# A change to a kernel

A Trainium2 kernel in raw Bass. Each change is traced through the code before it is run; then its result is given, and at the end why.

## The inputs

From the reference program:

~~~python
D_MODEL = 1024
BATCH = 1
SEQ = 256
DEPTH = 1
CHUNK = 64
Q_BLOCK = 128
SB_HEAD_DIM = 64
SB_HEADS = (D_MODEL // 2) // SB_HEAD_DIM
SB_WIDTH = SB_HEADS * SB_HEAD_DIM
GLA_HEADS = 4
GLA_DV = (D_MODEL // 2) // GLA_HEADS
GLA_DK = GLA_DV // 2
GLA_VWIDTH = GLA_HEADS * GLA_DV
GLA_KWIDTH = GLA_HEADS * GLA_DK
GLA_GATE_RANK = 16
GLA_TAU = 16.0
MIX_WIDTH = SB_WIDTH + GLA_VWIDTH
D_FF = 2816
CONV_WIDTH = 3
N_MOD = 6
EPS = 1e-6
IN_SPLITS = (SB_WIDTH, SB_WIDTH, SB_WIDTH,
             GLA_KWIDTH, GLA_KWIDTH, GLA_VWIDTH,
             GLA_VWIDTH, GLA_GATE_RANK)
IN_WIDTH = sum(IN_SPLITS)
DEPTH_2 = 2
N_A = DEPTH_2 // 2
N_B = DEPTH_2 - N_A
N_MEM = 256
HEAD_DIM = 64
RWKV_HEADS = 12
RWKV_DIM = RWKV_HEADS * HEAD_DIM
MEM_HEADS = 4
MEM_DIM = MEM_HEADS * HEAD_DIM
MIX_WIDTH_2 = RWKV_DIM + MEM_DIM
DECAY_LORA = 64
AAA_LORA = 64
MV_LORA = 32
GATE_LORA = 128
RWKV_IN = 3 * RWKV_DIM + DECAY_LORA + AAA_LORA + GATE_LORA
A_IN = RWKV_IN + MEM_DIM
MLA_HEADS = 12
def setup_inputs(seed=0):
    out = dict(first_inputs(seed))
    for name, value in second_inputs(seed + 1).items():
        if name != "x":
            out[name + "_2"] = value
    return out
def setup_inputs(seed=0):
    import zlib
    import numpy as np
    out = dict(_drawn_inputs(seed))
    spreads = {}
    factors = {'g_gla_out': 4.715,
     'g_norm2': 2.838,
     'b_conv': 5.502,
     'mem_norm_g_2': 8.0,
     'a_decay_up_2': 3.223,
     'a_lnx_g_2': 5.925,
     'a_lnx_b_2': 4.498,
     'a_norm2_g_2': 3.463,
     'kv_norm_g_2': 8.0,
     'kv_latent_g_2': 8.0,
     'b_norm1_g_2': 8.0,
     'b_q_norm_g_2': 8.0,
     'b_norm2_g_2': 4.748,
     'final_norm_g_2': 2.854}
    for name, (base, spread) in spreads.items():
        noise = np.random.default_rng([zlib.crc32(name.encode()), seed]).standard_normal(out[name].shape)
        drawn = base * np.exp(spread * noise) if base else spread * noise
        out[name] = __import__('jax').numpy.asarray(drawn.astype(out[name].dtype))
    for name, factor in factors.items():
        out[name] = (out[name] * factor).astype(out[name].dtype)
    return out
~~~

## The kernel

This version passes the check below. Parts that the changes do not touch are left out, as marked.

~~~python
import itertools
import math
from contextlib import ExitStack
import numpy as np
import concourse.bass as bass
from concourse import mybir
F = mybir.dt.float32
R = mybir.dt.float32r
I32 = mybir.dt.int32
ALU = mybir.AluOpType
ACT = mybir.ActivationFunctionType
AX = mybir.AxisListType.X
P = 128
T = 256
# ... lines 15 to 17 left out
NSPLIT = 3
# ... lines 19 to 50 left out
def constants():
# ... lines 52 to 72 left out
    half = 16
    inv = (np.float32(10000.0) ** (-np.arange(half, dtype=np.float32) / np.float32(half))).astype(np.float32)
# ... lines 75 to 112 left out
class Sig:
    def __init__(self, sem, step=1):
        self.sem, self.step, self.now, self.value, self.final = sem, step, 0, {}, False
    def tick(self, key):
        self.now += self.step
        assert self.value.setdefault(key, self.now) == self.now, key
        return self.sem, self.step
    def at(self, key):
        return self.sem, self.value[key] if self.final else self.value.get(key, 1)
# ... lines 122 to 131 left out
MUL, ADD, SUB, MAX, MIN = ALU.mult, ALU.add, ALU.subtract, ALU.max, ALU.min
def build(nc, A, outs):
    ctx = ExitStack()
    with ctx:
        sigs = []
        def sig(name, step=1):
            s = Sig(ctx.enter_context(nc.semaphore(name)), step)
            sigs.append(s)
            return s
        def sb(name, shape, dt=F, scope=ctx, side=None):
            return scope.enter_context(nc.sbuf_tensor(name, shape, dt, side=side))
        d_par, d_con0, d_con, d_x = (sig(f"landed_{n}", 16) for n in ("par", "con0", "con", "x"))
        d_mem, d_wfg = [sig(f"landed_mem{i}", 16) for i in range(4)], sig("landed_wfg", 16)
        d_mkv0 = [sig(f"landed_mkv0_{i}", 16) for i in range(4)]
        d_mkv = [sig(f"landed_mkv{i}", 16) for i in range(1, 4)]
        d_up, d_pos, d_out = (sig(f"landed_{n}", 16) for n in ("up", "pos", "out"))
        d_raw = [sig(f"landed_raw{i}", 16) for i in range(NRAW)]
        hi_made, lo_made = sig("w_hi_made"), sig("w_lo_made")
        chunk_done = sig("chunk_multiplied")
        mkv_done = sig("memory_chunk_multiplied")
        ada_done = sig("ada_chunk_scaled")
        evac_a, evac_v = sig("evacuated_by_act"), sig("evacuated_by_dve")
        h_hi_made, h_lo_made = sig("h_hi_made"), sig("h_lo_made")
        x_made = sig("x_made")
        sq_a, sq_v = sig("square_by_act"), sig("square_added_by_dve")
        rs_p, rs_a = sig("mean_by_pe"), sig("rs_by_act")
        ub_v = sig("scaled_by_dve")
        misc_pool, misc_a, misc_v = sig("const_by_pool"), sig("const_by_act"), sig("const_by_dve")
        ada_p = sig("ada_summed_by_pe")
        mod_v, mod_a = sig("mod_by_dve"), sig("mod_by_act")
        sb_p, sb_a, sb_v = sig("stick_by_pe"), sig("stick_by_act"), sig("stick_by_dve")
        gla_p, gla_a, gla_v = sig("gla_by_pe"), sig("gla_by_act"), sig("gla_by_dve")
        mem_a = sig("mem_by_act")
        up_a, up_v, m_hi_a, m_lo_v = sig("up_by_act"), sig("up_by_dve"), sig("m_hi_made"), sig("m_lo_made")
        down_p = sig("down_by_pe")
        in_a, in_v = sig("rwkv_in_by_act"), sig("rwkv_in_by_dve")
        fr_p, fr_a, fr_v = sig("front_by_pe"), sig("front_by_act"), sig("front_by_dve")
        bk_p, bk_a, bk_v = sig("back_by_pe"), sig("back_by_act"), sig("back_by_dve")
        at_p, at_a, at_v = sig("att_by_pe"), sig("att_by_act"), sig("att_by_dve")
        b_p, b_a, b_v = sig("mla_by_pe"), sig("mla_by_act"), sig("mla_by_dve")
        rope_a, rope_v = sig("rope_by_act"), sig("rope_by_dve")
        vec = sb("vec", [P, NVEC])
        con = sb("con", [P, NCON])
        raw = [sb(f"raw{i}", [P, SLOT]) for i in range(NRAW)]
        sb("pad_low", [P, 32])
        split = []
        for i, n in enumerate((0, 0, 0, 32, 32, 0)):
            if n:
                sb(f"pad_w{i}", [P, n])
            split.append(sb(f"whi{i}" if i < NSPLIT else f"wlo{i - NSPLIT}", [P, SLOT], R))
        hi_s, lo_s = split[0:NSPLIT], split[NSPLIT:2 * NSPLIT]
        X = sb("X", [P, 8, T])
# ... lines 184 to 188 left out
        h_hi = sb("h_hi", [P, 8, T], R, hx, "right")
        h_lo = sb("h_lo", [P, 8, T], R, hx, "right")
        ub = sb("ub", [P, 8, T])
        rs_t = sb("rs_t", [P, T])
        ssb = sb("ssb", [P, 3, T])
        adac = sb("adac", [P, 2, 2, P])
        masks = sb("masks", [P, 7, P], R)
# ... lines 196 to 208 left out
        bank = [two_banks[i // 2][:, 512 * (i % 2):512 * (i % 2) + 512] for i in range(8)]
# ... lines 210 to 217 left out
        def v2(b, n=2):
            return b[:, :].rearrange("p (a t) -> p a t", a=n)
# ... lines 220 to 225 left out
        def sp_chunk(sp, n):
            name, i = order[n]
            w = CHUNKS[name][1]
            if n >= NRAW:
                m = n - NRAW
                if order[m][0] == "ada":
                    sp.wait_ge(*ada_done.at(order[m][1]))
                else:
                    sp.wait_ge(*lo_made.at(split_k[order[m]]))
            sp.dma_start(raw[n % NRAW][:, 0:w], A[name][i]).then_inc(*d_raw[n % NRAW].tick(n))
# ... lines 236 to 241 left out
        def act_split(act, k):
# ... lines 243 to 249 left out
            if order[n] in ROTARY:
                for to, of in TWICE:
                    x = act.activation(by_128(hi_s[k % NSPLIT])[:, :, to], by_96(raw[n % NRAW])[:, :, of], ACT.Copy)
# ... lines 253 to 255 left out
        def dve_split(dve, k):
# ... lines 257 to 262 left out
            if order[n] in ROTARY:
                for to, of in TWICE:
                    x = dve.tensor_tensor(by_128(lo_s[s])[:, :, to], by_96(raw[n % NRAW])[:, :, of],
# ... lines 266 to 270 left out
        def pe_chunk(pe, name, i, b, xhi, xlo, nk, m=P, per=2, tok_major=False, first=None,
                     by_tile=(), run=8, beside=None):
            k = split_k[name, i]
            hi, lo = hi_s[k % NSPLIT], lo_s[k % NSPLIT]
# ... lines 275 to 277 left out
            if by_tile:
                for o, (n, kt) in enumerate(by_tile):
                    a, x = (lo if n == 1 else hi), (xlo if n == 2 else xhi)
# ... lines 281 to 284 left out
                    for j in range(n_j):
                        sp = o == len(by_tile) - 1 and j == n_j - 1
                        i_ = pe.matmul(b[0:m, j * T:(j + 1) * T], a[:, kt * step + j * m:kt * step + j * m + m],
                                       x[:, kt, :], start=o == 0 and j == 0, stop=sp)
                        if sp:
# ... lines 290 to 293 left out
            for n, (a, x) in enumerate(((hi, xhi), (lo, xhi), (hi, xlo))):
# ... lines 295 to 311 left out
                for j in range(n_j):
                    for kt in range(nk):
                        if first is not None and j == 0 and n != 1:
                            first(pe, n, kt)
                        st = n == 0 and j == 0 and kt == 0
                        sp = n == 2 and j == n_j - 1 and kt == nk - 1
                        if tok_major:
                            i_ = pe.matmul(b[:, j * m:(j + 1) * m], x[:, kt, j * P:j * P + P],
                                           a[:, kt * step:kt * step + m], start=st, stop=sp)
# ... lines 321 to 329 left out
        def done_at(name, i):
            return chunk_done.at(split_k[name, i])
# ... lines 332 to 339 left out
        def dve_square(dve, tag, kt):
            if 1 <= kt <= 6:
# ... lines 342 to 344 left out
                dve.tensor_tensor(ssb[:, 0, :], ssb[:, 0, :], ssb[:, 1, :], ADD).then_inc(*sq_v.tick((tag, kt)))
        def x2_buffer(j):
            return ub[:, j, :]
        def act_square_x2(act, kt):
# ... lines 349 to 351 left out
            act.activation(x2_buffer(j), X[:, kt, :], ACT.Square, scale=V("g_final", kt)).then_inc(*sq_a.tick(("x2", kt)))
        def dve_square_x2(dve, kt):
            if 1 <= kt <= 6:
# ... lines 355 to 357 left out
                dve.tensor_tensor(x2_buffer(0), x2_buffer(0), x2_buffer(1), ADD).then_inc(*sq_v.tick(("x2", kt)))
# ... lines 359 to 382 left out
        def dve_scale(dve, tag, kt, src, gains, rs):
            dve.scalar_tensor_tensor(out=ub[:, kt, :], in0=src[:, kt, :], scalar=gains[:, kt:kt + 1], in1=rs,
                                     op0=MUL, op1=MUL).then_inc(*ub_v.tick((tag, kt)))
        def act_shift(act, tag, shift):
            for kt in range(8):
                act.wait_ge(*ub_v.at((tag, kt)))
# ... lines 389 to 457 left out
        def dve_ada(dve, i):
# ... lines 459 to 488 left out
            dve.tensor_tensor(z[0], z[0], z[1], ADD).then_inc(*ada_done.tick(i))
# ... lines 490 to 499 left out
        def dve_mod(dve, o, n, plus, key):
# ... lines 501 to 505 left out
            x.then_inc(*mod_v.tick(key))
# ... lines 507 to 518 left out
        def dve_square8(dve, tag):
            q = squares[tag]
            dve.wait_ge(*sq_a.at((tag, 1)))
            dve.tensor_tensor(q[:, 0:4, :], q[:, 0:4, :], q[:, 4:8, :], ADD).then_inc(*sq_v.tick((tag, 0)))
            dve.wait_ge(*sq_v.at((tag, 0)))
            dve.tensor_tensor(q[:, 0:2, :], q[:, 0:2, :], q[:, 2:4, :], ADD).then_inc(*sq_v.tick((tag, 1)))
# ... lines 525 to 536 left out
        def pe_mkv(pe, c):
            w, b = mkv_w[c], bank[c % 2]
            if c == 0:
                turns = [(j, 2 * part + kt) for part in range(4) for j in range(2) for kt in range(2)]
            else:
                pe.wait_ge(*d_mkv[c - 1].at(0))
                turns = itertools.product(range(2), range(8))
# ... lines 544 to 560 left out
        def act_evac1(act, c):
            name, i = ONE[c]
            b = bank[c % 2]
            if name == "w_in" and i >= 10:
                g = gg[:, 2 * (i - 10):2 * (i - 10) + 2, :]
                act.wait_ge(*done_one(c))
                act.activation(g, v2(b), ACT.Exp, scale=-1.0).then_inc(*evac_a.tick((name, i, "exp")))
# ... lines 568 to 570 left out
                act.activation(g, g, ACT.Exp, scale=-1.0).then_inc(*evac_a.tick((name, i, "sig")))
# ... lines 572 to 592 left out
            act.activation(to, v2(b), ACT.Copy, scale=scale).then_inc(*evac_a.tick((name, i)))
        def dve_evac1(dve, c):
# ... lines 595 to 599 left out
            if name[:3] == "mkv":
                dve.wait_ge(*rs_a.at("mem"))
                to = mkA if name == "mkv_a" else mkB
                dve.tensor_tensor(to[:, :, :], v2(b), bc(rs_m, 2, T), MUL).then_inc(*evac_v.tick((name, i)))
            elif name == "w_gf":
                dve.tensor_copy(gf, b[0:16, 0:T]).then_inc(*evac_v.tick((name, i)))
            elif i == 7:
                dve.tensor_copy(gk[:, :, :], v2(b)).then_inc(*evac_v.tick((name, i)))
            else:
                g = gg[:, 2 * (i - 10):2 * (i - 10) + 2, :]
                dve.wait_ge(*evac_a.at((name, i, "sig")))
                dve.tensor_tensor(g, v2(b), g, MUL).then_inc(*evac_v.tick((name, i)))
# ... lines 612 to 656 left out
        def dve_z(dve, p):
            s = p % NW
            dve.wait_ge(*sb_a.at(("ln", p)))
            dve.scalar_tensor_tensor(out=sW[s][:, :, :], in0=zpair(p), scalar=0.0, in1=sW[s][:, :, :], op0=MAX,
                                     op1=ADD).then_inc(*sb_v.tick(("max", p)))
# ... lines 662 to 694 left out
        def dve_gate(dve):
            dve.wait_ge(*gla_p.at("gate"))
            for j in range(2):
                dve.tensor_scalar(g1[:, j, :], GA[:, j * T:j * T + T], V("b_fg2", j), None,
                                  ADD).then_inc(*gla_v.tick(("bias", j)))
# ... lines 700 to 709 left out
        def dve_scan(dve):
# ... lines 711 to 715 left out
            dve.tensor_tensor_scan(g2f, rmask[:, 0:512], g1f, 0.0, MUL, ADD).then_inc(*gla_v.tick("cum"))
# ... lines 717 to 751 left out
        def dve_kv(dve, p):
# ... lines 753 to 755 left out
            for c in range(4):
                src = (GA, GB)[c % 2][:, (c // 2) * 256:(c // 2) * 256 + 256]
                if c == 0:
                    dve.tensor_copy(S1[:, p, 0, :], src).then_inc(*gla_v.tick(("S", p, 0)))
                else:
                    dve.wait_ge(*gla_v.at(("S", p, c - 1)))
                    dve.scalar_tensor_tensor(out=S1[:, p, c, :], in0=S1[:, p, c - 1, :],
                                             scalar=gdec[:, p * 4 + c:p * 4 + c + 1], in1=src, op0=MUL,
                                             op1=ADD).then_inc(*gla_v.tick(("S", p, c)))
# ... lines 765 to 775 left out
        def dve_go(dve, par):
            dve.wait_ge(*gla_a.at(("sq", par)))
            dve.tensor_copy(og[:, par:4:2, :], v2((GA, GB)[par])).then_inc(*gla_v.tick(("og", par)))
        gsq = [g2, g1]
        def act_gsq(act, par):
            act.wait_ge(*gla_p.at("o"))
            act.activation(gsq[par][:, :, :], v2((GA, GB)[par]), ACT.Square).then_inc(*gla_a.tick(("sq", par)))
# ... lines 783 to 787 left out
        def act_grs(act, par):
            g = gsq[par][:, :, :]
            act.wait_ge(*gla_p.at(("sq", par)))
            act.activation(g, v2((GA, GB)[par]), ACT.Ln, bias=C("eps"), scale=1.0 / 128).then_inc(*gla_a.tick(("ln", par)))
# ... lines 792 to 828 left out
        def act_one(act):
# ... lines 830 to 845 left out
            act.wait_ge(*ub_v.at(("n1", 4)))
# ... lines 847 to 893 left out
        def dve_one(dve):
# ... lines 895 to 903 left out
            for kt in range(0, 8, 4):
                dve.tensor_tensor(ub[:, kt:kt + 4, :], X[:, kt:kt + 4, :], bc(rs_t[:, :], 4, T),
                                  MUL).then_inc(*ub_v.tick(("n1", kt)))
# ... lines 907 to 918 left out
            for kt in range(8):
# ... lines 920 to 922 left out
                dve.tensor_scalar(ub[:, kt, :], ub[:, kt, :], mod[:, 8 + kt:9 + kt], mod[:, kt:kt + 1], MUL,
                                  ADD).then_inc(*ub_v.tick(("h1", kt)))
                dve.wait_ge(*ub_v.at(("h1", kt)))
# ... lines 926 to 1051 left out
        GATE1, GATE2 = mod[:, 16:24], mod[:, 40:48]
# ... lines 1053 to 1065 left out
        def act_residual(act, name, then=None):
            for i in range(4):
                if i == 0 and name == "w_out":
                    act.wait_ge(*ada_p.at(17))
                if i == 3 and then is not None:
                    act.wait_ge(*done_at(name, 3))
                    for kt in range(8):
                        act_gain1(act, then[0], kt, X, then[1], x_made.at((name, kt)))
                for f in (2 * i, 2 * i + 1):
                    act.wait_ge(*x_made.at((name, f)))
                    act_square(act, name, f, X[:, f, :])
                if i < 3 or then is not None:
                    act_split(act, split_k[name, i] + 3)
        def act_residual_a(act):
            def squares(*fs):
                for f in fs:
                    act.wait_ge(*x_made.at(("a_out", f)))
                    act_square(act, "a_out", f, X[:, f, :])
# ... lines 1084 to 1087 left out
            act.wait_ge(*done_at("a_out", 3))
            for kt in range(8):
                act_gain1(act, "nf2", kt, X, V("a_g2", 0, 8), x_made.at(("a_out", kt)))
            squares(4, 5, 6, 7)
            act_split(act, split_k["a_out", 3] + 3)
        def dve_residual_a(dve):
            def tiles(i):
                dve.wait_ge(*done_at("a_out", i))
                for j in range(2):
                    f = 2 * i + j
                    dve.tensor_tensor(X[:, f, :], res_bank("a_out", i)[:, j * T:j * T + T], X[:, f, :],
                                      ADD).then_inc(*x_made.tick(("a_out", f)))
# ... lines 1100 to 1108 left out
            for kt in range(8):
                dve_gain1(dve, "nf2", kt, X, V("a_g2", 0, 8))
# ... lines 1111 to 1113 left out
        def dve_residual(dve, name, then=None):
            for i in range(4):
                dve.wait_ge(*done_at(name, i))
                for j in range(2):
                    f = 2 * i + j
                    src = res_bank(name, i)[:, j * T:j * T + T]
                    if name == "w_out":
                        dve.scalar_tensor_tensor(out=X[:, f, :], in0=src, scalar=GATE1[:, f:f + 1], in1=X[:, f, :],
                                                 op0=MUL, op1=ADD).then_inc(*x_made.tick((name, f)))
                    else:
                        dve.tensor_tensor(X[:, f, :], src, X[:, f, :], ADD).then_inc(*x_made.tick((name, f)))
                if i == 3 and then is not None:
                    for kt in range(8):
                        dve_gain1(dve, then[0], kt, X, then[1])
# ... lines 1128 to 1131 left out
                if name == "w_out" and i == 3:
                    dve_split(dve, split_k[name, 2] + 3)
                    return
                if name != "w_out" or i != 2:
                    dve_split(dve, split_k[name, i] + 3)
                else:
                    dve.wait_ge(*ada_p.at(19))
                    dve_mod(dve, 32, 8, True, "scale2")
                    dve_mod(dve, 24, 8, False, "shift2")
                    dve.wait_ge(*mod_v.at("scale2"))
                    dve.tensor_tensor(mod[:, 32:40], mod[:, 32:40], V("g_norm2", 0, 8), MUL).then_inc(*mod_v.tick("gain2"))
                    dve.wait_ge(*mod_v.at("gain2"))
        wait_bank = {"w_out": lambda pe, i: (wait_evac1(pe, N1 - 4 + i) if i > 1 else pe.wait_ge(*sb_a.at(("w", 2))))}
# ... lines 1145 to 1152 stand in the diff
        DOWN = {"w_up": "w_down", "a_gu": "a_down", "b_gu": "b_down"}
        BEFORE = {"w_up": "w_out", "a_gu": "a_out", "b_gu": "b_out"}
        GAIN = {"a_gu": "a_g2", "b_gu": "b_g2"}
        def pe_ffn(pe, tag, up):
            before = BEFORE[up]
            if up == "w_up":
                pe_spin(pe, bank[5], 3)
                pe_mean(pe, before, bank[4])
                pe_spin(pe, bank[5], 4)
            for i in range(22):
                b = bank[i % 4]
                if i < 4:
                    r = RBANK.get(before, (0, 1, 2, 3)).index(i)
                    pe.wait_ge(*x_made.at((before, 2 * r + 1)))
                elif up == "w_up":
# ... lines 1168 to 1173 left out
                    pe_ada(pe, 19 + i // 4)
                if i == 0 and up != "w_up":
                    pe_mean(pe, before, bank[4])
            down = DOWN[up]
            for f in range(8):
                b = bank[4 + f % 4]
                if f >= 4:
                    pe.wait_ge(*x_made.at(("down" + tag, f - 4)))
                elif f == 0:
                    pe.wait_ge(*rs_a.at(before))
                elif f == 3 and up == "w_up":
                    pe.wait_ge(*mod_v.at("gate2"))
                for half in range(2):
# ... lines 1187 to 1207 stand in the diff
            before = BEFORE[up]
            if up == "w_up":
                act_rs(act, before, bank[4])
                act_shift(act, "n" + tag, mod[:, 24:32])
                act_split(act, split_k["w_out", 3] + 3)
            for i in range(24):
                if i < 22:
                    b, z = bank[i % 4], u[i % NU]
                    if up == "w_up":
                        act.wait_ge(*done_at(up, i))
                        if i >= NU:
                            act.wait_ge(*m_lo_v.at((tag, i - NU)))
                        for j in range(2):
# ... lines 1221 to 1233 left out
                if i >= 2:
# ... lines 1235 to 1237 left out
                    act.activation(m_hi[:, i - 2, :], u[(i - 2) % NU][:, 0, :], ACT.Copy).then_inc(*m_hi_a.tick((tag, i - 2)))
            down = DOWN[up]
            for f in range(8):
                for half in range(2):
                    act_split(act, split_k[down, 2 * f + half] + 3)
                if then is not None:
                    if f == 0:
                        act.wait_ge(*done_at(up, 21))
                        if tag == "f1":
                            act.wait_ge(*misc_v.at("g12"))
                    act_gain1(act, then[0], f, X, then[1], x_made.at(("down" + tag, f)))
                act.wait_ge(*x_made.at(("down" + tag, f)))
                act_square(act, "down" + tag, f, X[:, f, :])
                if tag == "f1":
                    act_square_x2(act, f)
        def dve_ffn(dve, tag, up, then=None):
            before = BEFORE[up]
            if up == "w_up":
                dve.wait_ge(*rs_a.at(before))
                for kt in range(8):
                    dve_scale(dve, "n" + tag, kt, X, mod[:, 32:40], rs_t[:, :])
                dve_shift(dve, "n" + tag, mod[:, 24:32])
                dve_split(dve, split_k["w_out", 3] + 3)
            for i in range(24):
                if i < 22:
                    b, z = bank[i % 4], u[i % NU]
                    if up == "w_up":
                        for j in (1, 0):
                            f = i + 22 * j
                            dve.wait_ge(*up_a.at((tag, "tap2", i, j)))
                            dve.scalar_tensor_tensor(out=z[:, j, 1:T], in0=b[:, j * T:j * T + T - 1],
                                                     scalar=V("w_conv1", f), in1=z[:, j, 1:T], op0=MUL,
                                                     op1=ADD).then_inc(*up_v.tick((tag, "tap1", i, j)))
                        for j in (1, 0):
                            f = i + 22 * j
                            dve.wait_ge(*up_v.at((tag, "tap1", i, j)))
                            x = dve.scalar_tensor_tensor(out=z[:, j, 2:T], in0=b[:, j * T:j * T + T - 2],
                                                         scalar=V("w_conv0", f), in1=z[:, j, 2:T], op0=MUL, op1=ADD)
                        x.then_inc(*up_v.tick((tag, "tap0", i)))
                    else:
                        dve.wait_ge(*done_at(up, i))
                        if i == 0:
                            dve.wait_ge(*rs_a.at(before))
                        dve.tensor_tensor(z[:, 1, :], b[:, 0:T], rs_t[:, :], MUL).then_inc(*up_v.tick((tag, "rs", i)))
# ... lines 1282 to 1286 left out
                        dve.tensor_tensor(g12[:, :], V("g_final", 0, 8), V("a_g1", 0, 8), MUL).then_inc(*misc_v.tick("g12"))
                        dve_mod(dve, 40, 8, True, "gate2")
                        dve.wait_ge(*mod_v.at("gate2"))
                        dve.wait_ge(*misc_v.at("g12"))
                if 1 <= i < 23:
                    z, b = u[(i - 1) % NU], bank[(i - 1) % 4]
                    dve.wait_ge(*up_a.at((tag, "silu", i - 1)))
                    other = z[:, 0, :] if up == "w_up" else b[:, T:2 * T]
                    dve.tensor_tensor(z[:, 0, :], other, z[:, 1, :], MUL).then_inc(*up_v.tick((tag, "mul", i - 1)))
                if i >= 2:
                    dve.wait_ge(*m_hi_a.at((tag, i - 2)))
                    dve.tensor_tensor(m_lo[:, i - 2, :], u[(i - 2) % NU][:, 0, :], m_hi[:, i - 2, :].bitcast(F),
                                      SUB).then_inc(*m_lo_v.tick((tag, i - 2)))
            down = DOWN[up]
            for f in range(8):
                b = bank[4 + f % 4]
                dve_split(dve, split_k[down, 2 * f] + 3)
# ... lines 1304 to 1313 stand in the diff
                    dve_gain1(dve, then[0], f, X, then[1])
                dve_split(dve, split_k[down, 2 * f + 1] + 3)
                if then is not None and f < 7:
                    dve_gain1(dve, then[0], f, X, then[1])
                dve_square(dve, "down" + tag, f)
                if tag == "f1":
                    dve_square_x2(dve, f)
        class Head:
            def __init__(self, key, S, cp, st, rows):
                self.key, self.S, self.cp, self.rows, self.n = key, S, cp, rows, rows[1].stop
                self.mx, self.sums, self.inv = st[:, 0:2], st[:, 2:4], st[:, 4:6]
        ALL_KEYS, CAUSAL = (slice(0, 256), slice(256, 512)), (slice(0, 128), slice(128, 384))
        def qk_mem(q, mk, h):
            r0 = 64 * (h % 2)
            return q[r0:r0 + 64, h // 2, :], mk[r0:r0 + 64, h // 2, :]
        def pe_scores_mem(pe, hd, q, k):
            a, b = hd.rows
            pe.matmul(hd.S[:, a], q[:, 0:P], k, start=True, stop=False)
            pe.matmul(hd.S[:, b], q[:, P:T], k, start=False, stop=True).then_inc(*at_p.tick((hd.key, "s")))
        def dve_maxima(dve, hd):
            dve.wait_ge(*at_p.at((hd.key, "s")))
            for j, w in enumerate(hd.rows):
                x = dve.reduce_max(hd.mx[:, j:j + 1], hd.S[:, w], AX, negate=True)
            x.then_inc(*at_v.tick((hd.key, "max")))
        def act_weights(act, hd, before=None):
            act.wait_ge(*at_v.at((hd.key, "max")))
            if before is not None:
                act.wait_ge(*at_p.at((before.key, "o")))
# ... lines 1342 to 1344 left out
            x.then_inc(*at_a.tick((hd.key, "p")))
        def dve_normed(dve, hd):
            dve.wait_ge(*at_a.at((hd.key, "p")))
            dve.reciprocal(hd.inv, hd.sums).then_inc(*at_v.tick((hd.key, "inv")))
            dve.wait_ge(*at_v.at((hd.key, "inv")))
            for j, w in enumerate(hd.rows):
                x = dve.tensor_scalar(hd.cp[:, w], hd.cp[:, w], hd.inv[:, j:j + 1], None, MUL)
            x.then_inc(*at_v.tick((hd.key, "norm")))
        def pe_turn_q(pe, hd):
            pe.wait_ge(*at_v.at((hd.key, "norm")))
# ... lines 1355 to 1362 left out
            x.then_inc(*at_p.tick((hd.key, "t")))
        def act_turned(act, hd):
            act.wait_ge(*at_p.at((hd.key, "t")))
            act.activation(hd.cp[:, 0:hd.n], hd.S[:, 0:hd.n], ACT.Copy).then_inc(*at_a.tick((hd.key, "t")))
        def pe_weighted(pe, hd, o, v):
            rest = o if hd.rows is ALL_KEYS else o[:, P:T]
            pe.matmul(o, v[:, 0, :], hd.cp[:, 0:T], start=True, stop=False)
            pe.matmul(rest, v[:, 1, :], hd.cp[:, T:hd.n], start=False, stop=True).then_inc(*at_p.tick((hd.key, "o")))
# ... lines 1371 to 1429 left out
        def sp_up(sp):
            sp.wait_ge(*x_made.at(("downf1", 7)))
            sp.dma_start(upda[:, :], A["up_da"]).then_inc(*d_up.tick("da"))
            sp.dma_start(upg[:, :], A["up_g"]).then_inc(*d_up.tick("g"))
# ... lines 1434 to 1437 left out
        def dve_ain(dve, n):
            i = A_IN[n]
            b = ABANK[n]
            dve.wait_ge(*done_at("a_in", n))
            if i == 10:
                dve.scalar_tensor_tensor(out=qm[:, :, :], in0=v2(b), scalar=0.125, in1=bc(rs_t[:, :], 2, T), op0=MUL,
# ... lines 1444 to 1447 left out
            dve.tensor_tensor(ssb[:, 0:2, :], v2(b), bc(rs_t[:, :], 2, T), MUL).then_inc(*in_v.tick(("z", n)))
# ... lines 1449 to 1456 left out
        def act_lora(act):
# ... lines 1458 to 1460 left out
            act.activation(lo2[:, 1, :], lo2[:, 1, :], ACT.Sigmoid).then_inc(*in_a.tick("sig"))
        def dve_shift_token(dve, n):
# ... lines 1463 to 1465 left out
            for j in range(2):
# ... lines 1467 to 1469 left out
                dve.scalar_tensor_tensor(out=o[:, 1:T], in0=ssb[:, j, 0:T - 1], scalar=V("mu", f), in1=o[:, 1:T],
                                         op0=MUL, op1=ADD).then_inc(*in_v.tick(("p", i, j)))
# ... lines 1472 to 1481 left out
        def pe_front(pe, q, s):
            at, rt, b, k, v, t, sg, cu = front_of(q)
            if s == "up":
                pe.wait_ge(*in_a.at("sig"))
# ... lines 1486 to 1507 left out
        def act_front(act, q, s):
# ... lines 1509 to 1548 left out
            if s == "norm":
                act.wait_ge(*fr_p.at((q, "sq")))
                act.activation(t, v2(FA), ACT.Ln, bias=C("tiny")).then_inc(*fr_a.tick((q, "ln")))
# ... lines 1552 to 1625 left out
        def pe_back(pe, q, s):
# ... lines 1627 to 1630 left out
            X, E, XV, Re = blocks(at), blocks(k), blocks(b), k
# ... lines 1632 to 1774 left out
        def act_back(act, q, s):
# ... lines 1776 to 1798 left out
            if s == "N1":
                act.wait_ge(*bk_p.at((q, s)))
                act.activation(b, v2(A[:, 0:512]), ACT.Ln, bias=C("lnx_eps"), scale=1.0 / 64).then_inc(*bk_a.tick((q, "ln")))
                act.wait_ge(*bk_a.at((q, "ln")))
                act.activation(b, b, ACT.Exp, scale=-0.5).then_inc(*bk_a.tick((q, s)))
        def dve_back(dve, q, s):
# ... lines 1805 to 1807 left out
            X = blocks(at)
# ... lines 1809 to 1815 left out
            if s == "D":
                dve.wait_ge(*bk_v.at((q, "lv1")))
                dve.tensor_tensor(D, D, bc(C("id64"), 8, CH), ADD).then_inc(*bk_v.tick((q, s)))
# ... lines 1819 to 1825 left out
            if s[0] == "a":
                dve.wait_ge(*bk_p.at((q, s)))
                dve.tensor_tensor(eight(X), halves_of(A), mask8(LEVELS[int(s[1])]), MUL).then_inc(*bk_v.tick((q, s)))
            if s[0] == "b":
                dve.wait_ge(*bk_p.at((q, s)))
                dve.tensor_tensor(in_turn(D), halves_of(B), in_turn(D), ADD).then_inc(*bk_v.tick((q, s)))
# ... lines 1832 to 1834 left out
            if s == "X3":
                dve.wait_ge(*bk_p.at((q, s)))
                dve.tensor_tensor(by_parity(k), halves_of(A), by_parity(rt), ADD).then_inc(*bk_v.tick((q, s)))
            if s == "X4":
# ... lines 1839 to 1845 left out
                dve.tensor_tensor(QT.rearrange("p (c j) f -> p c j f", j=2),
                                  two[:, :, 256:384].rearrange("p c (j f) -> p c j f", f=CH),
                                  C("id64").rearrange("p (c j f) -> p c j f", c=1, j=1).to_broadcast([P, 2, 2, CH]),
                                  ADD).then_inc(*bk_v.tick((q, s)))
# ... lines 1850 to 1857 left out
            if s == "N0":
                dve.wait_ge(*bk_p.at((q, s)))
                dve.scalar_tensor_tensor(out=rt, in0=v2(B[:, 0:512]), scalar=-1.0 / 64, in1=rt, op0=MUL,
                                         op1=ADD).then_inc(*bk_v.tick((q, s)))
            if s == "N1":
# ... lines 1863 to 1866 left out
                for j in range(2):
                    n = 2 * q + j
                    dve.scalar_tensor_tensor(out=rt[:, j, :], in0=rt[:, j, :], scalar=V("lnx_g", n), in1=t[:, j, :],
                                             op0=MUL, op1=ADD).then_inc(*bk_v.tick((q, "bonus", j)))
                dve.wait_ge(*bk_v.at((q, "bonus", 1)))
                dve.wait_ge(*bk_p.at((q, "gate")))
                dve.tensor_tensor(rt, rt, v2(B[:, 512:1024]), MUL).then_inc(*bk_v.tick((q, "N2")))
        def pe_mem(pe, h, phase):
            hd = headsA[h]
            if phase == "scores":
                if h < 2:
                    pe.wait_ge(*in_v.at(("z", 0)))
                else:
                    pe.wait_ge(*at_a.at((headsA[h - 2].key, "t")))
# ... lines 1881 to 1883 left out
            else:
                pe.wait_ge(*at_a.at((hd.key, "t")))
# ... lines 1886 to 1893 left out
        def act_mem_pair(act, z):
            act.wait_ge(*at_p.at((headsA[2 * z + 1].key, "o")))
# ... lines 1896 to 2185 left out
        def dve_a(dve):
# ... lines 2187 to 2194 left out
            def root():
                dve.wait_ge(*rs_a.at("x2"))
                dve.tensor_tensor(rs_t[:, :], rs1, rs2, MUL).then_inc(*in_v.tick("rs"))
# ... lines 2198 to 2219 left out
            dve.tensor_scalar(oma[:, :], V("k_a", 0, 6), -1.0, 1.0, MUL, ADD).then_inc(*misc_v.tick("oma"))
# ... lines 2221 to 2363 left out
        turns = sb("turns", [P, T], F, sc)
# ... lines 2365 to 2380 left out
        def sp_pos(sp):
            sp.wait_ge(*x_made.at(("downf2", 7)))
            sp.dma_start(posi[:, :], A["pos"].partition_broadcast(P)).then_inc(*d_pos.tick(0))
# ... lines 2384 to 2386 left out
        def pe_scores(pe, s):
            hd = headsB[s]
            if s >= 3:
                pe.wait_ge(*at_a.at((headsB[s - 3].key, "t")))
# ... lines 2391 to 2401 left out
            pe.matmul(hd.S[:, 0:384], M_ID, M_IL, start=False, stop=True).then_inc(*at_p.tick((hd.key, "s")))
        def pe_values(pe, s):
            hd = headsB[s]
            pe.wait_ge(*at_a.at((hd.key, "t")))
# ... lines 2406 to 2412 left out
        def act_mix_b(act, n):
            f = tile_b(n)
            act.wait_ge(*at_p.at((("B", 2 * n + 1), "o")))
            act.wait_ge(*done_at("kv_down", 1))
# ... lines 2417 to 2422 left out
        def dve_angle(dve):
# ... lines 2424 to 2428 left out
            dve.tensor_scalar(turns[:, :], posf[:, :], C("per"), C("turn"), MUL, ADD).then_inc(*rope_v.tick("turns"))
            dve.wait_ge(*rope_v.at("turns"))
            dve.tensor_scalar(turns[:, :], turns[:, :], MAGIC, None, ADD).then_inc(*rope_v.tick("up"))
            dve.wait_ge(*rope_v.at("up"))
            dve.tensor_scalar(turns[:, :], turns[:, :], MAGIC, None, SUB).then_inc(*rope_v.tick("whole"))
        def dve_reduced(dve):
            dve.wait_ge(*rope_v.at("whole"))
            for n, part in enumerate((PI_A, PI_B, PI_C)):
                dve.scalar_tensor_tensor(out=posf[:, :], in0=turns[:, :], scalar=-part, in1=posf[:, :], op0=MUL,
                                         op1=ADD).then_inc(*rope_v.tick(("less", n)))
                dve.wait_ge(*rope_v.at(("less", n)))
            dve.tensor_scalar(posf[:, :], posf[:, :], C("phase"), None, ADD).then_inc(*rope_v.tick("phase"))
# ... lines 2441 to 2446 left out
        def dve_table(dve):
            dve.wait_ge(*rope_a.at("sin"))
            dve.tensor_scalar(qtab[ROPE, :], ktab[ROPE, :], QK_SCALE, None, MUL)
            dve.tensor_scalar(qtab[0:64, :], ktab[0:64, :], 0.0, QK_SCALE, MUL, ADD).then_inc(*rope_v.tick("table"))
# ... lines 2451 to 2478 left out
        def dve_scaled(dve, tag):
            n, o, _ = LAT[tag]
            dve.wait_ge(*rs_a.at(tag))
            for j in range(n):
                dve.scalar_tensor_tensor(out=ub[:, o + j, :], in0=ct[:, j, :],
                                         scalar=V("lat_g" if tag == "lat" else "qn_g", j), in1=rs_l[:, :], op0=MUL,
                                         op1=MUL).then_inc(*ub_v.tick((tag, j)))
        def act_part(act, tag):
            n, o, _ = LAT[tag]
            for j in range(n):
                act.wait_ge(*ub_v.at((tag, j)))
                act.activation(c_hi[:, o + j, :], ub[:, o + j, :], ACT.Copy).then_inc(*b_a.tick((tag, "hi", j)))
        def dve_part(dve, tag):
            n, o, _ = LAT[tag]
            for j in range(n):
                dve.wait_ge(*b_a.at((tag, "hi", j)))
                dve.tensor_tensor(c_lo[:, o + j, :], ub[:, o + j, :], c_hi[:, o + j, :].bitcast(F),
                                  SUB).then_inc(*b_v.tick((tag, "lo", j)))
        def wait_c(tag):
            def first(pe, n, kt):
                if n == 0:
                    pe.wait_ge(*b_a.at((tag, "hi", kt)))
                else:
                    pe.wait_ge(*b_v.at((tag, "lo", kt)))
            return first
        def act_bevac(act, c):
            name, i = BCH[c]
            b = BBANK[c]
            act.wait_ge(*done_at(name, i))
# ... lines 2508 to 2512 left out
        def dve_bevac(dve, c):
            name, i = BCH[c]
            b = BBANK[c]
            dve.wait_ge(*done_at(name, i))
            if c < 5:
                dve.wait_ge(*rs_a.at("downf2"))
            if c == 0:
                dve.tensor_tensor(ct[:, 0:2, :], v2(b), bc(rs_t[:, :], 2, T), MUL).then_inc(*b_v.tick(("evac", c)))
            elif c == 1:
                dve.tensor_tensor(kr[ROPE, :], b[ROPE, 0:T], rs_t[ROPE, :], MUL).then_inc(*b_v.tick(("evac", c)))
# ... lines 2523 to 2528 left out
            elif name == "b_in":
                dve.tensor_tensor(ct[:, 2 * i - 2:2 * i, :], v2(b), bc(rs_t[:, :], 2, T), MUL).then_inc(*b_v.tick(("evac", c)))
            else:
                dve.wait_ge(*rope_v.at("table"))
                dve.tensor_tensor(qc[:, 2 * i:2 * i + 2, :], v2(b), bc(qtab[:, :], 2, T), MUL).then_inc(*b_v.tick(("evac", c)))
# ... lines 2534 to 2653 left out
        def act_b(act):
            def gain():
                act.wait_ge(*done_at("a_down", 15))
# ... lines 2657 to 2876 left out
        def sp_mkv(sp, c):
            name, i = ONE[c]
            sp.dma_start(mkv_w[c], A[name][i]).then_inc(*d_mkv[c - 1].tick(0))
        def sp_program(sp):
            sp.dma_start(vec[:, :], A["vecs"]).then_inc(*d_par.tick(0))
            for n in range(len(order)):
                if n == 0:
                    for h in range(4):
                        t2, c2 = slice(2 * h, 2 * h + 2), slice(512 * h, 512 * h + 512)
                        sp.dma_start(mem[:, t2, :], A["memT"][:, t2, :]).then_inc(*d_mem[h].tick(0))
                        sp.dma_start(mkv_w[0][:, c2], A["mkv_a"][0][:, c2]).then_inc(*d_mkv0[h].tick(0))
                if n == 2:
                    sp.dma_start(con[:, 0:NFIRST], A["cons"][:, 0:NFIRST]).then_inc(*d_con0.tick(0))
                    sp_mkv(sp, 1)
                    sp.dma_start(X[:, :, :], A["xT"]).then_inc(*d_x.tick(0))
# ... lines 2892 to 2895 left out
                if order[n] == WHEN_CON:
                    sp.dma_start(con[:, NFIRST:NCON], A["cons"][:, NFIRST:NCON]).then_inc(*d_con.tick(0))
                    sp.dma_start(wfg[:, :], A["w_fg2"]).then_inc(*d_wfg.tick(0))
# ... lines 2899 to 2903 left out
            for j in range(4):
                sp.wait_ge(*x_made.at(("out", 2 * j + 1)))
                sp.dma_start(outs[:, 2 * j:2 * j + 2, :], X[:, 2 * j:2 * j + 2, :]).then_inc(*d_out.tick(j))
            sp.wait_ge(*d_out.at(3))
# ... lines 2908 to 3031 left out
~~~

## The check

Each version is built for the chip and then run in the instruction-level simulator with its race detector on. The run must end, and the outputs must be finite and agree with the reference within bounds. A version can fail by a data race, a semaphore race, a deadlock, NaN or inf, wrong values, a read of memory that it has not written, or a refusal by the build. The simulator fills memory that was never written with NaN and refuses most reads of bytes that still belong to an earlier tile.

## Change 1, to the kernel above

~~~diff
--- before.py
+++ after.py
@@ -1145,8 +1145,8 @@
         mix_of = {"w_out": (mm_hi, mm_lo)}
         sc.close()
         s2 = ExitStack()
-        m_hi = sb("m_hi", [P, 22, T], R, s2)
-        m_lo = sb("m_lo", [P, 22, T], R, s2)
+        gated = sb("gated", [P, 2, 22, T], R, s2)
+        m_hi, m_lo = gated[:, 0, :, :], gated[:, 1, :, :]
         NU = 4
         u = [sb(f"u{i}", [P, 2, T], F, s2) for i in range(NU)]
         s2.close()
@@ -1187,21 +1187,26 @@
                     k = split_k[down, 2 * f + half]
                     hi, lo = hi_s[k % NSPLIT], lo_s[k % NSPLIT]
                     pe.wait_ge(*hi_made.at(k))
-                    if f == 0 and half == 1:
-                        turns = [(n, kt) for kt in range(11) for n in range(3)]
+                    if f == 0:
+                        turns = [(n, kt) for kt in range(11) for n in range(2)]
+                    elif f < 7:
+                        turns = [(n, kt) for n in range(2) for kt in range(11)]
                     else:
                         turns = [(n, kt) for n in range(3) for kt in range(11)]
                     for o, (n, kt) in enumerate(turns):
-                        a, x = (lo if n == 1 else hi), (m_lo if n == 2 else m_hi)
+                        g = 11 * half + kt
+                        w = (lo if n == 1 else hi)[:, kt * P:kt * P + P]
                         if n == 1:
                             pe.wait_ge(*lo_made.at(k))
                         if f == 0 and n == 0:
-                            pe.wait_ge(*m_hi_a.at((tag, 11 * half + kt)))
-                        if f == 0 and n == 2:
-                            pe.wait_ge(*m_lo_v.at((tag, 11 * half + kt)))
+                            pe.wait_ge(*m_hi_a.at((tag, g)))
+                            pe.wait_ge(*m_lo_v.at((tag, g)))
                         last = o == len(turns) - 1
-                        x_ = pe.matmul(b[:, 0:T], a[:, kt * P:kt * P + P], x[:, 11 * half + kt, :],
-                                       start=half == 0 and o == 0, stop=half == 1 and last)
+                        st, sp = half == 0 and o == 0, half == 1 and last
+                        if f < 7 and n == 0:
+                            x_ = pe.matmul(v2(b), w, gated[:, :, g, :], start=st, stop=False)
+                        else:
+                            x_ = pe.matmul(b[:, 0:T], w, (m_lo if n == 2 else m_hi)[:, g, :], start=st, stop=sp)
                         if last:
                             x_.then_inc(*chunk_done.tick(k))
         def act_ffn(act, tag, up, then=None):
@@ -1304,10 +1309,21 @@
                 dve.wait_ge(*done_at(down, 2 * f + 1))
                 key = ("down" + tag, f)
                 if up == "w_up":
+                    if f < 7:
+                        dve.scalar_tensor_tensor(out=X[:, f, :], in0=b[:, T:2 * T], scalar=GATE2[:, f:f + 1],
+                                                 in1=X[:, f, :], op0=MUL, op1=ADD).then_inc(*ub_v.tick(key))
+                        dve.wait_ge(*ub_v.at(key))
                     dve.scalar_tensor_tensor(out=X[:, f, :], in0=b[:, 0:T], scalar=GATE2[:, f:f + 1], in1=X[:, f, :],
                                              op0=MUL, op1=ADD).then_inc(*x_made.tick(key))
                 else:
-                    dve.tensor_tensor(ub[:, f, :], b[:, 0:T], rs_t[:, :], MUL).then_inc(*ub_v.tick(key))
+                    of = b[:, 0:T]
+                    if f < 7:
+                        of = ub[:, f, :]
+                        dve.tensor_copy(of, b[:, T:2 * T]).then_inc(*ub_v.tick((key, "low")))
+                        dve.wait_ge(*ub_v.at((key, "low")))
+                        dve.tensor_tensor(of, b[:, 0:T], of, ADD).then_inc(*ub_v.tick((key, "sum")))
+                        dve.wait_ge(*ub_v.at((key, "sum")))
+                    dve.tensor_tensor(ub[:, f, :], of, rs_t[:, :], MUL).then_inc(*ub_v.tick(key))
                     dve.wait_ge(*ub_v.at(key))
                     dve.tensor_tensor(X[:, f, :], ub[:, f, :], X[:, f, :], ADD).then_inc(*x_made.tick(key))
                 if then is not None and f == 7:
~~~

### Trace

1. The diff, hunk by hunk.
- Hunk 1: `m_hi` and `m_lo`, each [P, 22, T] float32r, become the two views `gated[:, 0]` and `gated[:, 1]` of one tensor `gated` [P, 2, 22, T] in scope `s2`.
- Hunk 2, `pe_ffn` down loop: for f < 7 there are two turns per kt. n == 0 is one matmul into `v2(b)` with moving operand `gated[:, :, g, :]`, and n == 1 is lo weights times `m_hi` into `b[:, 0:T]`. f == 7 keeps three turns. The waits on `m_hi_a` and `m_lo_v` move. Banks 4 to 7, now columns 0 to 511.
- Hunk 3, `dve_ffn` down loop: for f < 7 VectorE also reads `b[:, T:2*T]`. New ticks on `ub_v` with `key`, `(key, "low")` and `(key, "sum")`, and `ub[:, f, :]` serves as scratch.

2. Space and names. Before: 2 × 22 × 256 × 4 = 45,056 bytes per partition. After: 2 × 22 × 256 × 4 = 45,056, with `u` following at the same offset. The writers are `act.activation(m_hi[:, i - 2, :], ...)` and `dve.tensor_tensor(m_lo[:, i - 2, :], ...)`, for i − 2 = 0..21, and they now write through `gated`, so each FFN fills all 44 rows under the new name. Lines left out could use the same bytes under other names; the address range is unchanged.

3. Shape of the wide matmul. `v2(b)` is [P, 2, 256] over the 512 fp32 columns of one bank, the limit that the Trainium skill's PSUM page states for one matmul output. The moving operand is [P, 2, 256] with an outer step of 22 × 256 = 5,632 elements. That is under the 32,768 limit of the step field and shorter than the 11,264-element row, so it stays inside the partition's row. For g = 21 the last element is 5,632 + 21 × 256 + 255 = 11,263, the final one in the row. Both operands are float32r in SBUF and the output is PSUM. The shapes agree.

4. Accumulation bits, f = 0, bank 4. Half 0 runs (0,0), (1,0), (0,1), ... up to (1,10). o = 0 is the wide matmul with `start=True`: it clears the bits of the bank and writes all 512 columns. Later wide matmuls add on 512 columns and n == 1 adds on columns 0..255. Half 1 has `st` false throughout. For f = 3, bank 7, the order is eleven wide matmuls, then eleven narrow ones, and o = 0 is again wide. The last turn is (1,10) for every f < 7, which takes the `else` branch with `stop=sp` and carries the `chunk_done` tick. Does the missing stop on columns 256..511 matter? The same page says the last flag has no observable effect, and the passing `pe_scores_mem` already ends a bank's group with a stop that covers only half its columns. For f = 7, bank 7, `start` at (0,0) writes columns 0..255 only, and VectorE reads only those. Result for f < 7: the lower half holds hi·m_hi + lo·m_hi, the upper half hi·m_lo, which together are the old three terms.

5. Is `m_lo` ready when the wide matmul reads it? At f = 0, n == 0 both `m_hi_a.at((tag, g))` and `m_lo_v.at((tag, g))` are awaited, for g = 0..10 in half 0 and 11..21 in half 1. The narrow turn for the same g follows those waits, and f ≥ 1 comes after all 22 pairs. Every row is covered before it is read.

6. Can the earlier wait on `m_lo_v` close a cycle? In half 0 the old order was all n = 0, then n = 1 with `lo_made.at(k)`, then `m_lo`. Now `lo_made.at(k)` is awaited at o = 1, after `m_lo` for g = 0. The split for (down, 0) is made three chunks ahead, during the up loop; those lines are left out. That wait now comes no later relative to VectorE's program than before: PE previously needed `lo_made(k)` before finishing half 0, and `m_lo` rows g = 0..21 come from VectorE's 24-trip loop, which depends on PE only through work that PE has already issued before the down loop. `dve_split(split_k[down, 0] + 3)` follows that loop and needs chunk (down, 0) done, which needs only rows 0..10. No wait points backwards.

7. Who else holds columns 256..511 of banks 4 to 7? Formerly the down loop wrote only the lower halves, but its `start` already cleared the bits of the whole bank. Bank 4: `pe_mean(pe, before, bank[4])` is read by `act_rs`, and PE waits `rs_a.at(before)` at f == 0. Bank 5: `pe_spin` is PE's own, and matmuls complete in program order per the Trainium skill's page TensorE: Matmul & The Clock Gate. Bank 7: for `w_up`, PE waits `mod_v.at("gate2")` at f == 3, which marks the last `dve_mod` read of the ada sums; `scale2` and `shift2` were read earlier behind their own waits. Bank 6, f = 2, has no special wait. Its earlier users precede the `x_made` waits at i < 4 of the up loop as far as the printed lines go; `res_bank`, `pe_ada` and `RBANK` are left out. No printed line keeps live data in an upper half across the down loop.

8. Reuse at f ≥ 4. PE waits `x_made.at(("down" + tag, f - 4))`. In the `w_up` branch the read of the upper half ticks `ub_v`, VectorE waits on it, and then the second instruction ticks `x_made`. In the other branch the copy, the sum and the scale each have a wait before the `x_made` tick. Both halves of bank 4 are thus read before f = 4 restarts it, and likewise bank 7 between f = 3 and f = 7.

9. VectorE operands and neighbours. Each new instruction takes one PSUM input: `in0=b[:, T:2 * T]` with X in SBUF, the copy, and `b[:, 0:T]` plus `of` in SBUF. Every read-after-write on `X[:, f]` or `ub[:, f]` has a wait. `GATE2` is ordered by the earlier `mod_v.at("gate2")` wait. In `w_up`, X + g·upper + g·lower is the old sum. In the other branch (lower + upper)·`rs_t` matches as well. The copy into `ub[:, f, :]` stands where the old first write stood, behind the same `done_at(down, 2 * f + 1)`, so earlier readers of `ub` are ordered as that write was. The `w_up` branch writes no `ub` bytes, leaving `x2_buffer` alone.

10. Semaphore keys. For `w_up` the key ("downf1", f) is new on `ub_v`; the printed keys there are ("n…", kt), ("h1", kt), ("lat", j) and similar, with no clash. All printed `ub_v` ticks come from VectorE with step 1, and `Sig` recomputes values by key, so later waits shift consistently: 7 extra ticks for f1 and 14 for each other FFN. Each tick is followed at once by its own wait.

11. Weighing. No fault was found on the printed lines. The riskiest new access is the matmul write to columns 256..511 of banks 4 to 7, closed by `rs_a.at(before)`, `mod_v.at("gate2")` and `x_made.at(("down" + tag, f - 4))`. The residual risks are an unseen user of an upper half and the builder's handling of the 3-D float32r matmul. The forecast is a pass.

Verdict before the run: it passes the check (chance of passing: 80 in 100).

### Result

The version passed the check. It also gave the right result on a Trainium2 chip.

## Why change 1 passed

A near version failed with a data race:

~~~text
PsumBankConflict: PSUM bank conflict (core 0): DVE READ(banks3) and the earlier PE WRITE(banks3) both use PSUM bank 7, partitions 0-31, and nothing orders them: the earlier instruction is PE instruction #2464 and engine DVE is only synchronized with PE instructions through #2453.
Prior Instruction I-7716 :  PE Matmult wait:S[w_lo_made]>=55 out=[dt.float32@banks3_set+512:[[1024, 128], [1, 256]]] in=[dt.float32r@gated_set+5376:[[11264, 128], [1, 256]], dt.float32r@wlo0_set+1280:[[2048, 128], [1, 128]]] start_tensor_calc=False stop_tensor_calc=True tile_size=(128, 128) tile_position=(0, 0)  update:S[chunk_multiplied]++1
[cut]
~~~

From that version to this one (the hunks that bear on the fault; one other is left out):

~~~diff
--- before.py
+++ after.py
@@ -1190,8 +1190,11 @@
                     if f == 0:
                         turns = [(n, kt) for kt in range(11) for n in range(2)]
+                    elif f < 7:
+                        turns = [(n, kt) for n in range(2) for kt in range(11)]
                     else:
-                        turns = [(n, kt) for n in range(2) for kt in range(11)]
+                        turns = [(n, kt) for n in range(3) for kt in range(11)]
                     for o, (n, kt) in enumerate(turns):
                         g = 11 * half + kt
+                        w = (lo if n == 1 else hi)[:, kt * P:kt * P + P]
                         if n == 1:
                             pe.wait_ge(*lo_made.at(k))
@@ -1200,12 +1203,9 @@
                             pe.wait_ge(*m_lo_v.at((tag, g)))
                         last = o == len(turns) - 1
-                        if n == 0:
-                            x_ = pe.matmul(v2(b), hi[:, kt * P:kt * P + P], gated[:, :, g, :],
-                                           start=half == 0 and o == 0, stop=False)
-                            if f == 7 and half == 1 and kt == 10:
-                                x_.then_inc(*down_p.tick(tag))
+                        st, sp = half == 0 and o == 0, half == 1 and last
+                        if f < 7 and n == 0:
+                            x_ = pe.matmul(v2(b), w, gated[:, :, g, :], start=st, stop=False)
                         else:
-                            x_ = pe.matmul(b[:, 0:T], lo[:, kt * P:kt * P + P], m_hi[:, g, :],
-                                           start=False, stop=half == 1 and last)
+                            x_ = pe.matmul(b[:, 0:T], w, (m_lo if n == 2 else m_hi)[:, g, :], start=st, stop=sp)
                         if last:
                             x_.then_inc(*chunk_done.tick(k))
@@ -1307,25 +1307,22 @@
                 b = bank[4 + f % 4]
                 dve_split(dve, split_k[down, 2 * f] + 3)
+                dve.wait_ge(*done_at(down, 2 * f + 1))
                 key = ("down" + tag, f)
-                if f == 7:
-                    dve.wait_ge(*down_p.at(tag))
-                else:
-                    dve.wait_ge(*done_at(down, 2 * f + 1))
                 if up == "w_up":
-                    dve.scalar_tensor_tensor(out=X[:, f, :], in0=b[:, T:2 * T], scalar=GATE2[:, f:f + 1], in1=X[:, f, :],
-                                             op0=MUL, op1=ADD).then_inc(*ub_v.tick(key))
-                    dve.wait_ge(*ub_v.at(key))
-                    if f == 7:
-                        dve.wait_ge(*done_at(down, 15))
+                    if f < 7:
+                        dve.scalar_tensor_tensor(out=X[:, f, :], in0=b[:, T:2 * T], scalar=GATE2[:, f:f + 1],
+                                                 in1=X[:, f, :], op0=MUL, op1=ADD).then_inc(*ub_v.tick(key))
+                        dve.wait_ge(*ub_v.at(key))
                     dve.scalar_tensor_tensor(out=X[:, f, :], in0=b[:, 0:T], scalar=GATE2[:, f:f + 1], in1=X[:, f, :],
                                              op0=MUL, op1=ADD).then_inc(*x_made.tick(key))
                 else:
-                    dve.tensor_tensor(ub[:, f, :], b[:, T:2 * T], rs_t[:, :], MUL).then_inc(*ub_v.tick((key, "low")))
-                    dve.wait_ge(*ub_v.at((key, "low")))
-                    dve.tensor_tensor(X[:, f, :], ub[:, f, :], X[:, f, :], ADD).then_inc(*ub_v.tick((key, "added")))
-                    dve.wait_ge(*ub_v.at((key, "added")))
-                    if f == 7:
-                        dve.wait_ge(*done_at(down, 15))
-                    dve.tensor_tensor(ub[:, f, :], b[:, 0:T], rs_t[:, :], MUL).then_inc(*ub_v.tick(key))
+                    of = b[:, 0:T]
+                    if f < 7:
+                        of = ub[:, f, :]
+                        dve.tensor_copy(of, b[:, T:2 * T]).then_inc(*ub_v.tick((key, "low")))
+                        dve.wait_ge(*ub_v.at((key, "low")))
+                        dve.tensor_tensor(of, b[:, 0:T], of, ADD).then_inc(*ub_v.tick((key, "sum")))
+                        dve.wait_ge(*ub_v.at((key, "sum")))
+                    dve.tensor_tensor(ub[:, f, :], of, rs_t[:, :], MUL).then_inc(*ub_v.tick(key))
                     dve.wait_ge(*ub_v.at(key))
                     dve.tensor_tensor(X[:, f, :], ub[:, f, :], X[:, f, :], ADD).then_inc(*x_made.tick(key))
~~~

The change puts live data in `b[:, T:2 * T]` and gives VectorE a second read of the bank that TensorE fills. It holds because `dve.wait_ge(*done_at(down, 2 * f + 1))` stands, for every f, before VectorE's first read of the bank (two reads for f < 7, one for f == 7), and `chunk_done` is ticked under `if last:` on the final matmul of half 1. Matmuls complete in program order, as step 7 notes, so that tick covers the whole group.

The near version replaced this wait at f == 7 with `dve.wait_ge(*down_p.at(tag))`, ticked on the wide matmul at `kt == 10` of half 1. Eleven `lo` times `m_hi` matmuls into `b[:, 0:T]` of bank 4 + 7 % 4 = 7 followed it. The message agrees: VectorE is synchronized through #2453, and the conflicting write is #2464, 11 later. I-7716 is the last narrow turn: `wlo0_set+1280` is kt = 10, `gated_set+5376` is `m_hi` row 21, and it carries the stop flag and the `chunk_multiplied` update. The message is cut before it prints the read, but in the diff the only read of bank 7 between the `down_p` wait and `done_at(down, 15)` is the one of `b[:, T:2 * T]`.

The deciding rule comes from the Trainium skill's PSUM — Partial Sum Buffer: two engines on one bank and quadrant collide even on disjoint columns. The near version on a chip: not run.

The trace in hindsight. Steps 4, 5 and 8 carried the forecast: the wide `start`, the waits on `m_hi_a` and `m_lo_v`, and the `x_made` wait at f ≥ 4. The deciding line, `done_at(down, 2 * f + 1)`, appears only in step 9 as ordering for `ub`; it was never tested as the guard between VectorE's bank reads and TensorE's writes. Steps 2, 6 and 7 rested on left-out lines: aliases of `gated`, the split for (down, 0), and `res_bank`, `pe_ada`, `RBANK`. The pass and the right result on the chip settle step 11's two doubts, the other users of the upper halves and the 3-D float32r matmul.

To carry over. When a change makes VectorE read another column range of a PSUM bank that TensorE accumulates into, check that the wait before the first read covers every matmul into that bank and quadrant that is not itself made to wait for the read, not only the matmuls into those columns.
